# A change to a kernel

A Trainium2 kernel in raw Bass. Each change is traced through the code before it is run; then its result is given, and at the end why.

## The inputs

From the reference program:

~~~python
D_MODEL = 1024
BATCH = 1
SEQ = 128
DEPTH = 1
DEC_BATCH = 1
DEC_SEQ = 1024
PAST_LEN = 256
GRID_W = 64
MIX_WIDTH = D_MODEL
POOL_WIDTH = MIX_WIDTH // 4
POOL_WINDOWS = (2, 4, 8, 16)
N_POOL_GROUPS = len(POOL_WINDOWS)
POOL_GROUP = POOL_WIDTH // N_POOL_GROUPS
NA_WIDTH = MIX_WIDTH // 2
NA_HEAD_DIM = 64
NA_HEADS = NA_WIDTH // NA_HEAD_DIM
NA_ROWS = 8
NA_COLS = 16
Q_BLOCK = 128
DN_WIDTH = MIX_WIDTH - POOL_WIDTH - NA_WIDTH
DN_HEAD_DIM = 64
DN_HEADS = DN_WIDTH // DN_HEAD_DIM
DN_CONV = 4
DN_CHUNK = 64
N_EXPERTS = 16
N_EXPERT_GROUPS = 4
EXPERTS_PER_GROUP = N_EXPERTS // N_EXPERT_GROUPS
TOP_K = 2
D_EXPERT = 512
IN_SIZES = (POOL_WIDTH, NA_WIDTH, NA_WIDTH, NA_WIDTH, 3 * DN_WIDTH, DN_WIDTH, 2 * DN_HEADS, 2 * DN_HEADS)
IN_WIDTH = sum(IN_SIZES)
EPS = 1e-6
F32 = jnp.float32
kernel_name = 'hybrid_pool_natten_deltanet_moe_diffusion_step'
~~~

The reference program's inputs, by name, type and shape:

~~~text
x_prompt: float32 [1, 128, 1024]
x_sample: float32 [1, 1024, 1024]
cache_na_k: float32 [1, 1, 8, 256, 64]
cache_na_v: float32 [1, 1, 8, 256, 64]
state_dn: float32 [1, 1, 2, 4, 64, 64]
c: float32 [1, 1024]
c_ctx: float32 [1024]
norm1_g: float32 [1, 1024]
norm2_g: float32 [1, 1024]
w_ada: float32 [1, 1024, 6144]
b_ada: float32 [1, 6144]
w_in: float32 [1, 1024, 2832]
w_out: float32 [1, 1024, 1024]
w_pool: float32 [1, 4, 64, 64]
pool_scale: float32 [1, 256]
q_norm_g: float32 [1, 64]
k_norm_g: float32 [1, 64]
rpb: float32 [1, 8, 15, 31]
dn_conv_w: float32 [1, 4, 768]
dn_a_log: float32 [1, 2, 4]
dn_dt_bias: float32 [1, 2, 4]
dn_norm_g: float32 [1, 64]
w_router: float32 [1024, 16]
b_router: float32 [16]
w_gate: float32 [1, 16, 1024, 512]
w_up: float32 [1, 16, 1024, 512]
w_down: float32 [1, 16, 512, 1024]
~~~

## The kernel

This version passes the check below. Parts that the changes do not touch are left out, as marked.

~~~python
import concourse.bass as bass
# ... lines 2 to 7 stand in the diff
P = 128
D = 1024
KD = D // P
CTX, LAT = 128, 1024
N_TOK = CTX + LAT
NT = N_TOK // P
# ... lines 14 to 17 left out
PAST = 256
N_EXP, GRP, TOP = 16, 4, 2
FF = 512
EPS = 1e-6
NEG = -1e30
GRID = 64
RPB_W = 31
RPB_REP = 66
RPB_ROW = RPB_REP * RPB_W
POOL_PAD = 8
POOL_CTX = POOL_PAD
POOL_LAT = POOL_CTX + CTX + POOL_PAD
POOL_ROW = POOL_LAT + LAT + POOL_PAD
CONV_CTX = 1
# ... lines 32 to 37 stand in the diff
COL_Q = COL_POOL + POOL_W
COL_K = COL_Q + NA_W
COL_V = COL_K + NA_W
COL_DN = COL_V + NA_W
COL_Z = COL_DN + 3 * DN_W
CST = {}
_at = 0
for _name, _n in (("ident", P), ("tri_f", P), ("tri_b", P), ("block", P), ("strict_f", P), ("strict_b", P),
                  ("level_f", 6 * P), ("level_b", 6 * P), ("colmask", GRID), ("before", P), ("ones", P),
                  ("grid16", 16), ("token", NT), ("over_id", OVER)):
    CST[_name] = (_at, _n)
    _at += _n
CST_W = _at
# ... lines 51 to 56 stand in the diff
        n = 1
        for x in shape:
            n *= x
        assert at + n <= s.WORDS, (at, n)
        v = arena[:, at:at + n]
        if len(shape) == 2:
            v = v.rearrange("p (a b) -> p a b", a=shape[0])
# ... lines 64 to 69 stand in the diff
    s.ident, s.tri_f, s.tri_b, s.block = cst("ident"), cst("tri_f"), cst("tri_b"), cst("block")
    s.strict_f, s.strict_b = cst("strict_f"), cst("strict_b")
    s.level_f, s.level_b = cst("level_f", 6, P), cst("level_b", 6, P)
    s.colmask, s.before, s.ones = cst("colmask"), cst("before"), cst("ones")
    s.grid16, s.token, s.over_id = cst("grid16"), cst("token"), cst("over_id")
    at = CST_W
    s.mod_a1 = view(at, KD, 2); at += 16
    s.mod_b1 = view(at, KD, 2); at += 16
    s.gain1 = view(at, KD); at += 8
    s.gain2 = view(at, KD); at += 8
# ... lines 80 to 88 left out
    s.silu = view(B, KD, 2)
    s.cond = view(B + 16, KD, 2)
    s.mod = view(B + 32, 6 * D)
    s.ada_ring = [view(B + 32 + 6 * D + i * 4096, KD, 512) for i in range(4)]
    s.b_ada = view(B + 32 + 6 * D + 4 * 4096, 6 * D)
    s.hT = view(B, KD, N_TOK)
# ... lines 95 to 100 left out
    s.w_ring = [view(37876 + 4096 * i, KD * 512) for i in range(2)]
# ... lines 102 to 123 left out
    at = 28516
# ... lines 125 to 138 left out
    at = 37876
# ... lines 140 to 153 left out
    s.w_out = view(21604, KD, D)
# ... lines 155 to 157 left out
    s.h2T = view(27648, KD, N_TOK)
# ... lines 159 to 161 left out
    s.w_router = view(41984, KD, N_EXP)
# ... lines 163 to 165 left out
    at = 52000
# ... lines 167 to 172 left out
    at = 27648
# ... lines 174 to 181 left out
        s.route[name] = view(at, N_EXP); at += N_EXP
    s.over_cmp = view(at, OVER, N_EXP)
    s.we_ring = [view(3072 + 4096 * i, 4096) for i in range(6)]
    s.hg = [view(27648 + 2048 * i, 2, D) for i in range(2)]
    s.hgT = [view(31744 + 2048 * i, KD, CAP) for i in range(2)]
# ... lines 187 to 192 stand in the diff
    s.y_hi = [view(14336 + D * i, D) for i in range(2)]
    s.y_lo = [view(16384 + D * i, D) for i in range(2)]
    s.big_a = view(37876, NT * DN_W)
    s.big_b = view(37876 + NT * DN_W, NT * DN_W)
def stage_modulation(nc, s, d):
    sem = s.sem
    loaded, exp_done = sem("small_loaded"), sem("cond_exp_done")
    ada_in = [sem(f"ada_in{i}") for i in range(4)]
    silu_done, rows_done, copied = sem("silu_done"), sem("mod_rows_done"), sem("mod_rows_copied")
    stored, turned, chain = sem("mod_rows_stored"), sem("mod_turned"), sem("mod_chain")
    w_ada = d["w_ada"][0].rearrange("(k p) n -> p k n", p=P)
    NB = 6 * D // 512
    with nc.Block() as block:
        @block.sync
        def _(sp):
            sp.dma_start(s.cst, d["consts"]).then_inc(loaded, 16)
            with nc.allow_non_contiguous_dma(reason="small vectors onto partitions"):
# ... lines 210 to 212 left out
                for h in range(2):
                    rows = slice(h * HEAD, (h + 1) * HEAD)
                    sp.dma_start(s.qgain[rows, :], d["q_norm_g"].rearrange("a b -> b a")).then_inc(loaded, 16)
                    sp.dma_start(s.kgain[rows, :], d["k_norm_g"].rearrange("a b -> b a")).then_inc(loaded, 16)
# ... lines 217 to 229 left out
        def _(act):
            act.wait_ge(loaded, 16 * 11)
            nc.scalar.activation(s.silu, s.cond, ACT.Silu).then_inc(silu_done, 1)
        @block.vector
        def _(dve):
            nc.vector.memset(s.epsc, EPS)
            for n in range(NB):
# ... lines 237 to 239 left out
                cols = slice(n * 512, (n + 1) * 512)
                nc.vector.tensor_tensor(s.mod[0:2, cols], s.bank[n % 2][0:2, :], s.b_ada[0:2, cols],
# ... lines 242 to 244 left out
            tr = s.bank[2][:, 0:32].rearrange("p (v k c) -> p v k c", v=2, k=KD)
            nc.vector.tensor_copy(s.mod_b1, tr[:, 0])
            for c in range(2):
                nc.vector.scalar_tensor_tensor(s.mod_a1[:, :, c], tr[:, 1, :, c], 1.0, s.gain1, ALU.add, ALU.mult)
        @block.tensor
        def _(pe):
            pe.wait_ge(silu_done, 1)
            for n in range(NB):
# ... lines 253 to 255 left out
                for k in range(KD):
                    mm = nc.tensor.matmul(s.bank[n % 2][0:2, :], s.silu[:, k, :], s.ada_ring[n % 4][:, k, :],
                                          start=(k == 0), stop=(k == KD - 1))
                mm.then_inc(rows_done, 1)
            pe.wait_ge(copied, NB)
            for v in range(2):
                for k in range(KD):
                    at = (v * KD + k) * 2
                    tr = nc.tensor.transpose(s.bank[2][:, at:at + 2], s.mod[0:2, v * D + k * P:v * D + (k + 1) * P],
                                             s.ident[0:2, 0:2])
            tr.then_inc(turned, 1)
def stage_norm1(nc, s, d):
    sem = s.sem
    x_in = [sem(f"x_in{i}") for i in range(NT)]
    squared, std_done, rstd_done = sem("n1_squared"), sem("n1_std_done"), sem("n1_rstd_done")
    xn_ready, turned, act_out, dve_out = sem("xn_ready"), sem("xn_turned"), sem("n1_act_out"), sem("n1_dve_out")
    def place(t):
        return [s.bank[2 * (t % 2)], s.bank[2 * (t % 2) + 1]]
    with nc.Block() as block:
        @block.sync
        def _(sp):
            for t in range(NT):
                src = d["x_prompt"][0] if t == 0 else d["x_sample"][0, (t - 1) * P:t * P, :]
                sp.dma_start(s.x_all[:, t, :], src).then_inc(x_in[t], 16)
        @block.scalar
        def _(act):
# ... lines 282 to 286 left out
            for t in range(NT):
                act.wait_ge(turned, t + 1)
                c = 0 if t == 0 else 1
                for k in range(KD // 2):
                    ps = place(t)[k // 4][:, (k % 4) * P:(k % 4 + 1) * P]
                    nc.scalar.activation(s.hT[:, k, t * P:(t + 1) * P], ps, ACT.Identity, bias=s.mod_b1[:, k, c:c + 1],
                                         scale=s.mod_a1[:, k, c:c + 1]).then_inc(act_out, 1)
        @block.vector
        def _(dve):
# ... lines 296 to 305 left out
            for t in range(NT):
# ... lines 307 to 310 left out
                for k in range(KD // 2, KD):
                    ps = place(t)[k // 4][:, (k % 4) * P:(k % 4 + 1) * P]
                    nc.vector.tensor_scalar(s.hT[:, k, t * P:(t + 1) * P], ps, s.mod_a1[:, k, c:c + 1],
                                            s.mod_b1[:, k, c:c + 1], ALU.mult, ALU.add).then_inc(dve_out, 1)
        @block.tensor
        def _(pe):
            for t in range(NT):
                pe.wait_ge(xn_ready, t + 1)
                if t >= 2:
                    pe.wait_ge(act_out, 4 * (t - 1))
                    pe.wait_ge(dve_out, 4 * (t - 1))
                for k in range(KD):
                    tr = nc.tensor.transpose(place(t)[k // 4][:, (k % 4) * P:(k % 4 + 1) * P],
                                             s.xn_ring[t % 3][:, k * P:(k + 1) * P], s.ident)
                tr.then_inc(turned, 1)
def stage_project(nc, s, d):
    sem = s.sem
# ... lines 328 to 331 left out
    product, act_out, dve_out, padded, v_stored = sem("proj_product"), sem("proj_act_out"), sem("proj_dve_out"), sem("proj_padded"), s.out_sem["v_stored"]
# ... lines 333 to 335 left out
    for g, (col, width, kind) in enumerate(groups):
# ... lines 337 to 357 left out
    with nc.Block() as block:
        @block.sync
        def _(sp):
# ... lines 361 to 365 left out
            sp.wait_ge(act_out, last_v // 2 + 1)
            sp.wait_ge(dve_out, last_v // 2 + 1)
# ... lines 368 to 371 left out
        def _(pool):
# ... lines 373 to 378 left out
            for i in range(OVER):
                pool.dma_start(d["slot_rows"][(N_EXP * CAP) + i * P:(N_EXP * CAP) + (i + 1) * P, :], s.zero_rows).then_inc(rows_zeroed, 16)
            pool.wait_ge(rows_zeroed, 16 * OVER)
        @block.scalar
        def _(act):
            for i in range(0, len(units), 2):
                act.wait_ge(product, i + 1)
                nc.scalar.copy(units[i][3], out_of(i)).then_inc(act_out, 1)
        @block.vector
        def _(dve):
            for i in range(1, len(units), 2):
                dve.wait_ge(product, i + 1)
                nc.vector.tensor_copy(units[i][3], out_of(i)).then_inc(dve_out, 1)
        @block.tensor
        def _(pe):
            for i, (g, wc, (t0, n), _) in enumerate(units):
                if i == 0 or units[i - 1][0] != g:
                    pe.wait_ge(w_loaded[g % 2], 16 * (g // 2 + 1))
                if i >= 4:
                    pe.wait_ge(act_out if i % 2 == 0 else dve_out, (i - 4) // 2 + 1)
# ... lines 399 to 406 left out
                mm.then_inc(product, 1)
def stage_heads(nc, s, d):
    sem = s.sem
    cache_in, gain_in = sem("cache_in"), sem("kgain_row_in")
    squared, summed, std_done, r_done = sem("qk_squared"), sem("qk_summed"), sem("qk_std_done"), sem("qk_r_done")
    scaled, turned, out = sem("qk_scaled"), sem("qk_turned"), sem("qk_out")
# ... lines 413 to 415 left out
    with nc.Block() as block:
        @block.sync
        def _(sp):
            for i in range(2):
                rows = slice(i * P, (i + 1) * P)
                sp.dma_start(s.kc_tm[:, i, :].rearrange("p (h d) -> p h d", h=NA_H),
                             d["cache_na_k"][0, 0, :, rows, :].rearrange("h p d -> p h d")).then_inc(cache_in, 16)
# ... lines 423 to 479 left out
    rows, kh = LAT // GRID, 8
    for i in range(rows // 2):
        first = [min(max(r - kh // 2, 0), rows - kh) for r in (2 * i, 2 * i + 1)]
# ... lines 483 to 487 left out
    sem = s.sem
    bias_in, bias_ready = [sem(f"bias_in{i}") for i in range(2)], sem("bias_ready")
    scored, biased, neg_max, weighted = sem("at_scored"), sem("at_biased"), sem("at_neg_max"), sem("at_weighted")
    turned, act_out, dve_out = sem("at_turned"), sem("at_act_out"), sem("at_dve_out")
# ... lines 492 to 657 left out
    sem = s.sem
    small_in, chain, conv_done, silu_done = sem("dn_small_in"), sem("dn_chain"), sem("conv_done"), sem("conv_silu_done")
    turned, act_out, dve_out = sem("dn_turned"), sem("dn_act_out"), sem("dn_dve_out")
# ... lines 661 to 763 left out
def stage_dn_scan(nc, s, d):
    sem = s.sem
    both = lambda name: [sem(f"{name}_{x}") for x in "fb"]
    state_in, state_out, start = sem("state_in"), s.out_sem["state_out"], sem("dn_start")
    kb_ready, kv_ready, turned, cast, kbt = both("kb_ready"), both("kv_ready"), both("sc_turned"), both("qk_cast"), both("kbt")
# ... lines 769 to 778 left out
    W = 4 * P
# ... lines 780 to 787 left out
    with nc.Block() as block:
# ... lines 789 to 836 left out
        def _(dve):
# ... lines 838 to 845 left out
            for n in range(NT):
# ... lines 847 to 887 left out
                for j in range(2):
                    for r in dirs:
                        c = chunk_order(r)[j]
                        rows, b = slice(c * HEAD, (c + 1) * HEAD), s.bank[4 * r:4 * r + 4]
                        S = (s.S_ctx if n == 0 else s.S_lat)[0:HEAD, r]
# ... lines 893 to 896 left out
                    for r in dirs:
# ... lines 898 to 900 left out
                        S = (s.S_ctx if n == 0 else s.S_lat)[0:HEAD, r]
# ... lines 902 to 910 left out
        def _(pe):
            for n in range(NT):
                for r in dirs:
# ... lines 914 to 925 left out
                    tr.then_inc(turned[r], 1)
# ... lines 927 to 929 left out
                    mm.then_inc(spread[r], 1)
                for r in dirs:
# ... lines 932 to 934 left out
                    for h in range(4):
# ... lines 936 to 938 left out
                        mm = nc.tensor.matmul(b[2][:, cols], s.skT[r][0:HEAD, cols], s.sqT[r][0:HEAD, cols], start=True, stop=True)
                    mm.then_inc(gram[r], 1)
                for m in range(1, 6):
                    for r in dirs:
                        b = s.bank[4 * r:4 * r + 4]
                        pe.wait_ge(inv_ready[r], 6 * n + m)
                        for h in range(4):
                            cols = slice(h * P, (h + 1) * P)
                            mm = nc.tensor.matmul(b[0][:, cols], s.LT[r][:, cols], s.X[r][:, cols], start=True, stop=True)
                        mm.then_inc(y_done[r], 1)
                    for r in dirs:
                        b = s.bank[4 * r:4 * r + 4]
                        pe.wait_ge(y_ready[r], 5 * n + m)
                        for h in range(4):
                            cols = slice(h * P, (h + 1) * P)
                            if m < 5:
                                nc.tensor.matmul(b[1][:, cols], s.Z[r][:, cols], s.Y[r][:, cols], start=True, stop=True)
                            mm = nc.tensor.matmul(b[2][:, cols], s.Y[r][:, cols], s.Z[r][:, cols], start=True, stop=True)
                        mm.then_inc(dxz[r], 1)
                for r in dirs:
# ... lines 959 to 961 left out
                    for h in range(4):
                        cols, hd = slice(h * P, (h + 1) * P), slice(h * HEAD, (h + 1) * HEAD)
                        nc.tensor.matmul(b[0][0:HEAD, cols], s.kg[r][:, hd], s.Z[r][:, cols], start=True, stop=True)
                        mm = nc.tensor.matmul(b[1][:, hd], s.Z[r][:, cols], s.vb[r][:, hd], start=True, stop=True)
                    mm.then_inc(wu_done[r], 1)
                for j in range(2):
                    for r in dirs:
                        c = chunk_order(r)[j]
                        rows, b = slice(c * HEAD, (c + 1) * HEAD), s.bank[4 * r:4 * r + 4]
                        S = (s.S_ctx if n == 0 else s.S_lat)[0:HEAD, r]
# ... lines 972 to 976 left out
                        for h in range(4):
                            hd = slice(h * HEAD, (h + 1) * HEAD)
                            mm = nc.tensor.matmul(b[0][rows, hd], heads(s.swT[r])[0:HEAD, h, rows], S[:, h, :], start=True, stop=True)
                        mm.then_inc(ws_done[r], 1)
                    for r in dirs:
                        c = chunk_order(r)[j]
                        rows, b = slice(c * HEAD, (c + 1) * HEAD), s.bank[4 * r:4 * r + 4]
                        S = (s.S_ctx if n == 0 else s.S_lat)[0:HEAD, r]
# ... lines 985 to 989 left out
                        for h in range(4):
# ... lines 991 to 993 left out
                            mm = nc.tensor.matmul(b[3][0:HEAD, hd], s.kd[r][rows, hd], s.vn[r][rows, hd], start=True, stop=True)
                        mm.then_inc(step_done[r], 1)
def stage_dn_finish(nc, s, d):
    sem = s.sem
# ... lines 998 to 1000 left out
    with nc.Block() as block:
# ... lines 1002 to 1005 left out
        def _(act):
            nc.scalar.activation(s.big_a, s.o_dn.rearrange("p t c -> p (t c)"), ACT.Square).then_inc(squared, 1)
            nc.scalar.activation(s.big_b.rearrange("p (t c) -> p t c", t=NT), s.zba[:, :, 0:DN_W], ACT.Silu).then_inc(z_done, 1)
# ... lines 1009 to 1025 left out
def stage_pool(nc, s, d):
    sem = s.sem
# ... lines 1028 to 1033 left out
    with nc.Block() as block:
# ... lines 1035 to 1060 left out
        def _(pe):
            pe.wait_ge(pooled, 1)
            pe.wait_ge(wp_in, 64)
            for i, (c, (at, _, n)) in enumerate(units):
                for half in range(2):
                    rows = slice(half * HEAD, (half + 1) * HEAD)
                    mm = nc.tensor.matmul(s.bank[i][rows, 0:n], s.w_pool[rows, c, :], s.pooled[rows, c, at:at + n], start=True, stop=True)
                mm.then_inc(mapped, 1)
# ... lines 1069 to 1073 left out
def stage_turn_mix(nc, s, d):
    sem = s.sem
    turned, out = sem("mix_turned"), sem("mix_out")
    with nc.Block() as block:
        @block.tensor
        def _(pe):
            for t in range(NT):
                if t >= 4:
                    pe.wait_ge(out, t - 3)
                for c in range(2):
                    tr = nc.tensor.transpose(s.bank[t % 4][:, c * P:(c + 1) * P], s.o_dn[:, t, c * P:(c + 1) * P], s.ident)
                tr.then_inc(turned, 1)
# ... lines 1086 to 1091 left out
def stage_output(nc, s, d):
    sem = s.sem
    w_in, g_in, x_in = sem("w_out_in"), sem("g1_in"), [sem(f"xr_in{i}") for i in range(2)]
    product, gated, added = sem("out_product"), sem("out_gated"), sem("out_added")
    mix = [s.o_poolT[:, c] for c in range(2)] + [s.o_naT[:, c] for c in range(4)] + [s.o_dnT[:, c] for c in range(2)]
    with nc.Block() as block:
        @block.sync
        def _(sp):
            wv = d["w_out"][0].rearrange("(k p) n -> p k n", p=P)
            for half in range(2):
                sp.dma_start(s.w_out[:, :, half * 512:(half + 1) * 512], wv[:, :, half * 512:(half + 1) * 512]).then_inc(w_in, 16)
            for c in range(2):
                sp.dma_start(s.g1_row[:, c, :], d["mod_rows"][c:c + 1, 2 * D:3 * D].to_broadcast([P, D])).then_inc(g_in, 16)
            for t in range(NT):
                if t >= 2:
                    sp.wait_ge(added, t - 1)
                src = d["x_prompt"][0] if t == 0 else d["x_sample"][0, (t - 1) * P:t * P, :]
                sp.dma_start(s.xr_ring[t % 2], src).then_inc(x_in[t % 2], 16)
        @block.tensor
        def _(pe):
            pe.wait_ge(w_in, 32)
            for t in range(NT):
                if t >= 4:
                    pe.wait_ge(gated, t - 3)
                for half in range(2):
                    for k in range(KD):
                        mm = nc.tensor.matmul(s.bank[2 * (t % 4) + half], mix[k][:, t * P:(t + 1) * P],
                                              s.w_out[:, k, half * 512:(half + 1) * 512], start=(k == 0), stop=(k == KD - 1))
                mm.then_inc(product, 1)
# ... lines 1121 to 1129 left out
def stage_norm2(nc, s, d):
    sem = s.sem
    rows_in, squared, std_done, rstd_done, chain = [sem("n2_" + n) for n in ("in", "sq", "std", "rstd", "chain")]
    a_done, h_half, h_ready, h_stored = sem("n2_a"), sem("n2_half"), sem("h2_ready"), [sem(f"h2_stored{i}") for i in range(3)]
    turned, act_out, dve_out, zeroed = sem("h2_turned"), sem("h2_act_out"), sem("h2_dve_out"), sem("slots_zeroed")
    zero_set = sem("zero_set")
    logits_done = sem("logits_done")
    with nc.Block() as block:
        @block.sync
        def _(sp):
            for c in range(2):
                sp.dma_start(s.b2_row[:, c, :], d["mod_rows"][c:c + 1, 3 * D:4 * D].to_broadcast([P, D])).then_inc(rows_in, 16)
# ... lines 1142 to 1147 stand in the diff
                sp.wait_ge(h_ready, t + 1)
                sp.dma_start(d["h2_rows"][t * P:(t + 1) * P, :], s.h2_ring[t % 3]).then_inc(h_stored[t % 3], 16)
            for i in range(3):
                sp.wait_ge(h_stored[i], 16 * NT // 3)
            sp.wait_ge(zeroed, 16)
        @block.scalar
        def _(act):
# ... lines 1155 to 1158 left out
            for t in range(NT):
                act.wait_ge(turned, t + 1)
                nc.scalar.copy(s.h2T[:, 0:4, t * P:(t + 1) * P], s.bank[2 * (t % 2)].rearrange("p (a b) -> p a b", a=4)).then_inc(act_out, 1)
        @block.vector
        def _(dve):
# ... lines 1164 to 1181 left out
            for t in range(NT):
# ... lines 1183 to 1185 left out
                nc.vector.tensor_copy(s.h2T[:, 4:8, t * P:(t + 1) * P],
                                      s.bank[2 * (t % 2) + 1].rearrange("p (a b) -> p a b", a=4)).then_inc(dve_out, 1)
        @block.tensor
        def _(pe):
            for t in range(NT):
                pe.wait_ge(h_ready, t + 1)
                if t >= 2:
                    pe.wait_ge(act_out, t - 1)
                    pe.wait_ge(dve_out, t - 1)
                for k in range(KD):
                    tr = nc.tensor.transpose(s.bank[2 * (t % 2) + k // 4][:, (k % 4) * P:(k % 4 + 1) * P],
                                             s.h2_ring[t % 3][:, k * P:(k + 1) * P], s.ident)
                tr.then_inc(turned, 1)
            pe.wait_ge(act_out, NT)
            pe.wait_ge(dve_out, NT)
            pe.wait_ge(rows_in, 96)
            for t in range(NT):
                for k in range(KD):
                    mm = nc.tensor.matmul(s.bank[4][:, t * N_EXP:(t + 1) * N_EXP], s.h2T[:, k, t * P:(t + 1) * P],
                                          s.w_router[:, k, :], start=(k == 0), stop=(k == KD - 1))
            mm.then_inc(logits_done, 1)
def stage_route(nc, s, d):
    sem = s.sem
# ... lines 1209 to 1211 left out
    with nc.Block() as block:
# ... lines 1213 to 1236 left out
        def _(dve):
# ... lines 1238 to 1266 left out
            nc.vector.nop().then_inc(mask_ready, 1)
# ... lines 1268 to 1280 left out
            for k in range((N_TOK - CAP + P - 1) // P):
                link(nc.vector.tensor_scalar(R["o16"], R["total"], CAP + k * P + 0.5, None, ALU.is_gt))
                tt(R["over"], R["over"], R["o16"], ALU.add)
            link(nc.vector.tensor_tensor_scan(R["cum"], s.ones[:, 0:N_EXP], R["over"], 0.0, ALU.mult, ALU.add))
            tt(R["o16"], R["cum"], R["over"], ALU.subtract)
            link(nc.vector.tensor_scalar(R["o16"], R["o16"], float(P), float((N_EXP - 1) * CAP), ALU.mult, ALU.add))
            tt(R["o16"], R["o16"], s.grid16, ALU.subtract)
            link(nc.vector.tensor_scalar(R["tmp"], R["slot"], CAP - 0.5, None, ALU.is_gt))
# ... lines 1289 to 1294 left out
            tt(R["lo"], R["lo"], R["hi"], ALU.subtract)
# ... lines 1296 to 1298 left out
            nc.vector.nop().then_inc(slots_ready, 1)
# ... lines 1300 to 1302 left out
            tt(R["rank"], R["weight"], R["rank"], ALU.subtract)
            link(nc.vector.tensor_reduce(s.w_lo, t16(R["rank"]), AX.X, ALU.add))
            ex = R["rank"][:, 0:OVER].rearrange("p (a b) -> p a b", b=1)
            wide = s.over_cmp
            link(nc.vector.tensor_tensor(wide, R["cum"].unsqueeze(1).to_broadcast([P, OVER, N_EXP]),
                                         s.over_id.unsqueeze(2).to_broadcast([P, OVER, N_EXP]), ALU.is_le))
            link(nc.vector.tensor_reduce(R["tmp"][:, 0:OVER], wide, AX.X, ALU.add))
# ... lines 1310 to 1443 stand in the diff
    FB = FF // P
    Wv = [s.we_ring[j].rearrange("p (k n) -> p k n", n=(FF, FF, D)[j]) for j in range(3)]
    kinds = ("w_gate", "w_up", "w_down")
    sem = s.sem
    idx_in, w_in, rows_in, turned, out = sem("fu_idx"), sem("fu_w"), sem("fu_rows"), sem("fu_turned"), sem("fu_out")
    gate_up, silu_done, hid_ready, down, y_ready, stored = [sem("fu_" + n) for n in ("gate_up", "silu", "hid", "down", "y", "stored")]
    counted = [idx_in, w_in, turned, out, gate_up, silu_done, hid_ready, down, y_ready, stored]
    with nc.If(n_over > 0):
        with nc.Fori(0, OVER) as o:
            with nc.Block() as block:
                @block.sync
                def _(sp):
                    with nc.allow_non_contiguous_dma(reason="one token number per slot"):
                        sp.dma_start(s.further_idx, d["slot_token"][bass.ds(first + o * P, P), :]).then_inc(idx_in, 16)
                    e = sp.value_load(s.over_table[0:1, bass.ds(o, 1)], min_val=0, max_val=N_EXP - 1)
                    for j, kind in enumerate(kinds):
                        src = d[kind][0].rearrange("e (k p) n -> p (e k) n", p=P)
                        k = src.shape[1] // N_EXP
                        sp.dma_start(Wv[j], src[:, bass.ds(e * k, k), :]).then_inc(w_in, 16)
                    sp.wait_ge(y_ready, 4)
                    sp.dma_start(d["slot_rows"][bass.ds(first + o * P, P), :], s.y_ring[0]).then_inc(stored, 16)
                    sp.wait_ge(stored, 16)
                @block.gpsimd
                def _(pool):
                    pool.wait_ge(idx_in, 16)
                    nc.gpsimd.indirect_dma_start(out=s.hg[0][:, 0, :], out_offset=None, in_=d["h2_rows"],
# ... lines 1470 to 1472 left out
                def _(pe):
                    pe.wait_ge(rows_in, o * 16 + 16)
                    for k in range(KD):
                        tr = nc.tensor.transpose(s.bank[k // 4][:, (k % 4) * P:(k % 4 + 1) * P], s.hg[0][:, 0, k * P:(k + 1) * P], s.ident)
                    tr.then_inc(turned, 1)
                    pe.wait_ge(out, 2)
                    pe.wait_ge(w_in, 48)
                    for f in range(FB):
                        for j in range(2):
                            for k in range(KD):
                                mm = nc.tensor.matmul(s.bank[2 + f][:, j * P:(j + 1) * P], Wv[j][:, k, f * P:(f + 1) * P],
                                                      s.hgT[0][:, k, 0:P], start=(k == 0), stop=(k == KD - 1))
                        mm.then_inc(gate_up, 1)
                    pe.wait_ge(hid_ready, FB)
                    for half in range(2):
                        for f in range(FB):
                            mm = nc.tensor.matmul(s.bank[6 + half], s.hid[0][:, f, 0:P], Wv[2][:, f, half * 512:(half + 1) * 512],
                                                  start=(f == 0), stop=(f == FB - 1))
                    mm.then_inc(down, 1)
                @block.scalar
                def _(act):
                    act.wait_ge(turned, 1)
                    for half in range(2):
                        nc.scalar.copy(s.hgT[0][:, 4 * half:4 * half + 4, 0:P], s.bank[half].rearrange("p (a b) -> p a b", a=4)).then_inc(out, 1)
                    for f in range(FB):
                        act.wait_ge(gate_up, f + 1)
                        nc.scalar.activation(s.further_gate[:, f, :], s.bank[2 + f][:, 0:P], ACT.Silu).then_inc(silu_done, 1)
                @block.vector
                def _(dve):
                    for f in range(FB):
                        dve.wait_ge(silu_done, f + 1)
                        nc.vector.tensor_tensor(s.hid[0][:, f, 0:P], s.further_gate[:, f, :], s.bank[2 + f][:, P:2 * P], ALU.mult).then_inc(hid_ready, 1)
                    dve.wait_ge(down, 1)
                    for half in range(2):
                        nc.vector.tensor_copy(s.y_ring[0][:, half * 512:(half + 1) * 512], s.bank[6 + half]).then_inc(y_ready, 2)
# ... lines 1508 to 1511 left out
def stage_combine(nc, s, d):
    sem = s.sem
    g_in, in_hi, in_lo = sem("g2_in"), [sem(f"y_hi{i}") for i in range(2)], [sem(f"y_lo{i}") for i in range(2)]
    chain, ready, stored = sem("cb_chain"), sem("y_ready"), s.out_sem["y_out"]
    with nc.Block() as block:
        @block.sync
        def _(sp):
            for c in range(2):
                sp.dma_start(s.g2_row[:, c, :], d["mod_rows"][c:c + 1, 5 * D:6 * D].to_broadcast([P, D])).then_inc(g_in, 16)
            for t in range(NT):
                sp.wait_ge(ready, t + 1)
                dst = d["out_y_prompt"][0] if t == 0 else d["out_y_sample"][0, (t - 1) * P:t * P, :]
                sp.dma_start(dst, s.x1[:, t, :]).then_inc(stored, 16)
# ... lines 1525 to 1578 left out
def pool_counts():
    import numpy as np
    out = np.ones((P, 2, POOL_ROW), np.float32)
    for g, win in enumerate((2, 4, 8, 16)):
        for at, n in ((POOL_CTX, CTX), (POOL_LAT, LAT)):
# ... lines 1584 to 1590 left out
IN_SHAPES = {
    "x_prompt": (1, CTX, D), "x_sample": (1, LAT, D), "cache_na_k": (1, 1, NA_H, PAST, HEAD),
    "cache_na_v": (1, 1, NA_H, PAST, HEAD), "state_dn": (1, 1, 2, DN_H, HEAD, HEAD), "c": (1, D), "c_ctx": (D,),
    "norm1_g": (1, D), "norm2_g": (1, D), "w_ada": (1, D, 6 * D), "b_ada": (1, 6 * D), "w_in": (1, D, IN_W),
    "w_out": (1, D, D), "w_pool": (1, 4, HEAD, HEAD), "pool_scale": (1, POOL_W), "q_norm_g": (1, HEAD),
    "k_norm_g": (1, HEAD), "dn_conv_w": (1, 4, 3 * DN_W), "dn_a_log": (1, 2, DN_H), "dn_dt_bias": (1, 2, DN_H),
    "dn_norm_g": (1, HEAD), "w_router": (D, N_EXP), "b_router": (N_EXP,), "w_gate": (1, N_EXP, D, FF),
    "w_up": (1, N_EXP, D, FF), "w_down": (1, N_EXP, FF, D),
}
def declare(nc, inputs):
# ... lines 1601 to 1606 left out
    for name, a in own.items():
        a = np.ascontiguousarray(a)
        arrays[f"in_{name}"] = a
        d[name] = nc.dram_tensor(f"in_{name}", a.shape, F32, kind="ExternalInput").ap()
    outs = [("out_y_prompt", (1, CTX, D)), ("out_y_sample", (1, LAT, D)), ("out_k", (1, 1, NA_H, CTX, HEAD)),
            ("out_v", (1, 1, NA_H, CTX, HEAD)), ("out_state", (1, 1, 2, DN_H, HEAD, HEAD))]
    for name, shape in outs:
        d[name] = nc.dram_tensor(name, shape, F32, kind="ExternalOutput").ap()
    d["rpb_rows"] = nc.dram_tensor("rpb_rows", (NA_H * 15, RPB_ROW), F32).ap()
    d["mod_rows"] = nc.dram_tensor("mod_rows", (2, 6 * D), F32).ap()
    d["h2_rows"] = nc.dram_tensor("h2_rows", (N_TOK, D), F32).ap()
    d["slot_token"] = nc.dram_tensor("slot_token", (SLOTS, 1), U32).ap()
# ... lines 1619 to 1624 stand in the diff
    s.bank = [psum[:, 512 * i:512 * (i + 1)] for i in range(8)]
    s.pair = [psum[:, 1024 * i:1024 * (i + 1)] for i in range(4)]
    return arrays, d, [n for n, _ in outs], s
def run_stage(nc, s, d, stage):
    held = []
    def sem(name):
        held.append(nc.alloc_semaphore(name))
        return held[-1]
    s.sem = sem
# ... lines 1634 to 1645 left out
~~~

## The check

Each version is built for the chip and then run in the instruction-level simulator with its race detector on. The run must end, and the outputs must be finite and agree with the reference within bounds. A version can fail by a data race, a semaphore race, a deadlock, NaN or inf, wrong values, a read of memory that it has not written, or a refusal by the build. The simulator fills memory that was never written with NaN and refuses most reads of bytes that still belong to an earlier tile.

## Change 1, to the kernel above

~~~diff
--- before.py
+++ after.py
@@ -2,6 +2,7 @@
 from concourse import mybir
 F32 = mybir.dt.float32
 U32 = mybir.dt.uint32
+F32R = mybir.dt.float32r
 ALU = mybir.AluOpType
 ACT = mybir.ActivationFunctionType
 AX = mybir.AxisListType
@@ -32,6 +33,8 @@
 CONV_LAT = CONV_CTX + CTX + 2 + 1
 CONV_ROW = CONV_LAT + LAT + 2
 CAP = 256
+UNITS = 6
+UNIT_X, UNIT_H = 7, 6
 OVER = (2 * N_TOK - 2 * CAP) // P
 SLOTS = N_EXP * CAP + OVER * P
 COL_POOL = 0
@@ -51,6 +54,7 @@
 class Store:
     pass
 def views(nc, s):
+    base = (nc.sbuf_base + 31) // 32 * 32
     arena = nc.alloc_sbuf_tensor("arena", [P, s.WORDS], F32)
     s.arena = arena
     def view(at, *shape):
@@ -64,6 +68,12 @@
         elif len(shape) == 3:
             v = v.rearrange("p (a b c) -> p a b c", a=shape[0], b=shape[1])
         return v
+    def parts(name, at, *shape):
+        n = 1
+        for x in shape:
+            n *= x
+        v = nc.alloc_sbuf_tensor_at(name, [P, n], F32R, offset=base + 4 * at)[:, :]
+        return v.rearrange("p (a b) -> p a b", a=shape[0]) if len(shape) == 2 else v
     s.view = view
     s.cst = view(0, CST_W)
     cst = lambda name, *shape: view(CST[name][0], *(shape or (CST[name][1],)))
@@ -187,6 +197,16 @@
     s.hid = [view(35840 + 1024 * i, 4, CAP) for i in range(2)]
     s.sg = [view(37888 + 256 * i, CAP) for i in range(2)]
     s.y_ring = [view(38400 + 1024 * i, D) for i in range(3)]
+    s.unit_x = [view(3072 + 2048 * i, 2048) for i in range(UNIT_X)]
+    s.unit_low = [parts(f"unit_low{i}", 3072 + 2048 * i, 2048) for i in range(UNIT_X)]
+    s.unit_high = [parts(f"unit_high{i}", 17408 + 2048 * i, 2048) for i in range(UNIT_H)]
+    s.hg_rows = view(29696, 2, D)
+    s.hgT_high = parts("hgT_high", 31744, KD, CAP)
+    s.hgT_low = parts("hgT_low", 33792, KD, CAP)
+    s.hid_high = parts("hid_high", 35840, 4, CAP)
+    s.hid_low = parts("hid_low", 36864, 4, CAP)
+    s.hid_whole = [view(38400 + 256 * i, CAP) for i in range(2)]
+    s.y_rows = [view(38912 + 1024 * i, D) for i in range(3)]
     s.further_gate = view(41472, 4, P)
     s.further_idx = view(41984, 1).bitcast(U32)
     s.g2_row = view(12288, 2, D)
@@ -1142,6 +1162,8 @@
                 sp.dma_start(s.a2_row[:, c, :], d["mod_rows"][c:c + 1, 4 * D:5 * D].to_broadcast([P, D])).then_inc(rows_in, 16)
             sp.dma_start(s.n2_row, d["norm2_g"].to_broadcast([P, D])).then_inc(rows_in, 16)
             sp.dma_start(s.w_router, d["w_router"].rearrange("(k p) e -> p k e", p=P)).then_inc(rows_in, 16)
+            for j in range(UNIT_X):
+                load_unit(sp, s, d, j)
             sp.wait_ge(zero_set, 1)
             sp.dma_start(d["slot_token"].rearrange("(p a) b -> p (a b)", p=P), s.zero_slots).then_inc(zeroed, 16)
             for t in range(NT):
@@ -1310,134 +1332,196 @@
             link(nc.vector.tensor_scalar(R["tmp"][:, 0:OVER], R["tmp"][:, 0:OVER], float(N_EXP - 1), None, ALU.min))
             nc.vector.tensor_copy(s.over_table[:, 0:OVER], R["tmp"][:, 0:OVER])
             nc.vector.tensor_copy(s.over_table[:, OVER:OVER + 1], R["cum"][:, N_EXP - 1:N_EXP])
+def unit_source(d, j):
+    e, half = j // UNITS, (j % UNITS) // 2 % 2
+    kind = ("w_gate", "w_up", "w_gate", "w_up", "w_down", "w_down")[j % UNITS]
+    if kind == "w_down":
+        half = j % 2
+    src = d[kind][0, e].rearrange("(k p) n -> p k n", p=P)
+    k = src.shape[1] // 2
+    return src[:, half * k:(half + 1) * k, :]
+def load_unit(sp, s, d, j):
+    src = unit_source(d, j)
+    sp.dma_start(s.unit_x[j % UNIT_X].rearrange("p (k n) -> p k n", n=src.shape[2]), src).then_inc(s.unit_in[j % UNIT_X], 16)
 def stage_experts(nc, s, d):
     sem = s.sem
-    w_in = [sem(f"we_in{i}") for i in range(6)]
-    gathered, turned, act_out, dve_out = [sem(f"gathered{i}") for i in range(2)], sem("hg_turned"), sem("hg_act_out"), sem("hg_dve_out")
-    gate_up, silu_done, hid_ready, down_done = sem("gate_up"), sem("hid_silu"), sem("hid_ready"), sem("down_done")
+    high_done, low_done, unit_used = sem("unit_high"), sem("unit_low"), sem("unit_used")
+    gathered, turned, rows_high, rows_low = sem("gathered"), sem("hg_turned"), sem("rows_high"), sem("rows_low")
+    gate_up, silu_done, hid_done = sem("gate_up"), sem("hid_silu"), sem("hid_done")
+    hid_high, hid_low, down_done = sem("hid_high"), sem("hid_low"), sem("down_done")
     y_act, y_dve, y_stored = sem("y_act"), sem("y_dve"), [sem(f"y_stored{i}") for i in range(3)]
-    kinds = ("w_gate", "w_up", "w_down")
-    FB = FF // P
-    def place(e, j):
-        return (3 * e + j) % 6
+    FB, KH = FF // P, KD // 2
+    N_UNITS = UNITS * N_EXP
+    def high(j, n):
+        return s.unit_high[j % UNIT_H].rearrange("p (k n) -> p k n", n=n)
+    def low(j, n):
+        return s.unit_low[j % UNIT_X].rearrange("p (k n) -> p k n", n=n)
     with nc.Block() as block:
         @block.sync
         def _(sp):
-            for e in range(N_EXP):
-                for j, kind in enumerate(kinds):
-                    if e >= 2:
-                        if kind == "w_down":
-                            sp.wait_ge(down_done, 2 * (e - 1))
-                        else:
-                            sp.wait_ge(gate_up, FB * (e - 1))
-                    src = d[kind][0, e].rearrange("(k p) n -> p k n", p=P)
-                    dst = s.we_ring[place(e, j)].rearrange("p (k n) -> p k n", n=src.shape[2])
-                    sp.dma_start(dst, src).then_inc(w_in[place(e, j)], 16)
+            for j in range(UNIT_X, N_UNITS):
+                sp.wait_ge(unit_used, j - UNIT_X + 1)
+                load_unit(sp, s, d, j)
         @block.gpsimd
         def _(pool):
             for e in range(N_EXP):
-                if e >= 2:
-                    pool.wait_ge(turned, 2 * (e - 1))
+                if e >= 1:
+                    pool.wait_ge(turned, 2 * e)
                 for i in range(2):
-                    nc.gpsimd.indirect_dma_start(out=s.hg[e % 2][:, i, :], out_offset=None, in_=d["h2_rows"],
+                    nc.gpsimd.indirect_dma_start(out=s.hg_rows[:, i, :], out_offset=None, in_=d["h2_rows"],
                                                  in_offset=bass.IndirectOffsetOnAxis(ap=s.slot_idx[:, 2 * e + i:2 * e + i + 1], axis=0)
-                                                 ).then_inc(gathered[e % 2], 16)
+                                                 ).then_inc(gathered, 16)
         @block.scalar
         def _(act):
+            def split(j):
+                if j >= N_UNITS:
+                    return
+                act.wait_ge(s.unit_in[j % UNIT_X], 16 * (j // UNIT_X + 1))
+                if j >= UNIT_H:
+                    act.wait_ge(unit_used, j - UNIT_H + 1)
+                nc.scalar.copy(s.unit_high[j % UNIT_H], s.unit_x[j % UNIT_X]).then_inc(high_done, 1)
             def turned_out(e):
                 for i in range(2):
                     act.wait_ge(turned, 2 * e + i + 1)
-                    if e >= 2:
-                        act.wait_ge(gate_up, FB * (e - 1))
-                    nc.scalar.copy(s.hgT[e % 2][:, 0:4, i * P:(i + 1) * P], s.bank[0].rearrange("p (a b) -> p a b", a=4)).then_inc(act_out, 1)
+                    for b in range(2):
+                        nc.scalar.copy(s.hgT_high[:, 4 * b:4 * b + 4, i * P:(i + 1) * P],
+                                       s.bank[2 * i + b].rearrange("p (a b) -> p a b", a=4)).then_inc(rows_high, 1)
+            def hid_split(u):
+                act.wait_ge(hid_done, u + 1)
+                nc.scalar.copy(s.hid_high[:, u % FB, :], s.hid_whole[u % 2]).then_inc(hid_high, 1)
+            split(0)
+            split(1)
             turned_out(0)
             for e in range(N_EXP):
+                for j in range(2, UNITS):
+                    split(UNITS * e + j)
                 for f in range(FB):
                     u = FB * e + f
                     act.wait_ge(gate_up, u + 1)
                     if u >= 2:
-                        act.wait_ge(hid_ready, u - 1)
-                    nc.scalar.activation(s.sg[u % 2], s.bank[2 + u % 2][:, 0:CAP], ACT.Silu).then_inc(silu_done, 1)
+                        act.wait_ge(hid_done, u - 1)
+                    nc.scalar.activation(s.sg[u % 2], s.bank[4 + f][:, 0:CAP], ACT.Silu).then_inc(silu_done, 1)
+                    if f >= 1:
+                        hid_split(u - 1)
+                hid_split(FB * e + FB - 1)
                 if e + 1 < N_EXP:
                     turned_out(e + 1)
+                split(UNITS * (e + 1))
+                split(UNITS * (e + 1) + 1)
                 for i in range(2):
                     v = 2 * e + i
                     act.wait_ge(down_done, v + 1)
                     if v >= 3:
                         act.wait_ge(y_stored[v % 3], 16 * (v // 3))
-                    nc.scalar.copy(s.y_ring[v % 3][:, 0:512], s.bank[4 + 2 * i]).then_inc(y_act, 1)
+                    nc.scalar.copy(s.y_rows[v % 3][:, 0:512], s.bank[2 * i]).then_inc(y_act, 1)
                     act.wait_ge(y_act, v + 1)
                     act.wait_ge(y_dve, v + 1)
-                    act.dma_start(d["slot_rows"][v * P:(v + 1) * P, :], s.y_ring[v % 3]).then_inc(y_stored[v % 3], 16)
+                    act.dma_start(d["slot_rows"][v * P:(v + 1) * P, :], s.y_rows[v % 3]).then_inc(y_stored[v % 3], 16)
             for i in range(3):
                 act.wait_ge(y_stored[i], 16 * len(range(i, 2 * N_EXP, 3)))
         @block.vector
         def _(dve):
+            def split(j):
+                if j >= N_UNITS:
+                    return
+                dve.wait_ge(high_done, j + 1)
+                nc.vector.tensor_tensor(s.unit_low[j % UNIT_X], s.unit_x[j % UNIT_X], s.unit_high[j % UNIT_H].bitcast(F32), ALU.subtract).then_inc(low_done, 1)
             def turned_out(e):
                 for i in range(2):
-                    dve.wait_ge(turned, 2 * e + i + 1)
-                    if e >= 2:
-                        dve.wait_ge(gate_up, FB * (e - 1))
-                    nc.vector.tensor_copy(s.hgT[e % 2][:, 4:8, i * P:(i + 1) * P], s.bank[1].rearrange("p (a b) -> p a b", a=4)).then_inc(dve_out, 1)
+                    for b in range(2):
+                        dve.wait_ge(rows_high, 4 * e + 2 * i + b + 1)
+                        cols = slice(i * P, (i + 1) * P)
+                        nc.vector.tensor_tensor(s.hgT_low[:, 4 * b:4 * b + 4, cols], s.bank[2 * i + b].rearrange("p (a b) -> p a b", a=4),
+                                                s.hgT_high[:, 4 * b:4 * b + 4, cols].bitcast(F32), ALU.subtract).then_inc(rows_low, 1)
+            def hid_split(u):
+                dve.wait_ge(hid_high, u + 1)
+                nc.vector.tensor_tensor(s.hid_low[:, u % FB, :], s.hid_whole[u % 2], s.hid_high[:, u % FB, :].bitcast(F32),
+                                        ALU.subtract).then_inc(hid_low, 1)
+            split(0)
+            split(1)
             turned_out(0)
             for e in range(N_EXP):
+                for j in range(2, UNITS):
+                    split(UNITS * e + j)
                 for f in range(FB):
                     u = FB * e + f
                     dve.wait_ge(silu_done, u + 1)
-                    if e >= 2 and f == 0:
-                        dve.wait_ge(down_done, 2 * (e - 1))
-                    nc.vector.tensor_tensor(s.hid[e % 2][:, f, :], s.sg[u % 2], s.bank[2 + u % 2][:, CAP:2 * CAP], ALU.mult).then_inc(hid_ready, 1)
+                    if u >= 2:
+                        dve.wait_ge(hid_low, u - 1)
+                    nc.vector.tensor_tensor(s.hid_whole[u % 2], s.sg[u % 2], s.bank[4 + f][:, CAP:2 * CAP], ALU.mult).then_inc(hid_done, 1)
+                    if f >= 1:
+                        hid_split(u - 1)
+                hid_split(FB * e + FB - 1)
                 if e + 1 < N_EXP:
                     turned_out(e + 1)
+                split(UNITS * (e + 1))
+                split(UNITS * (e + 1) + 1)
                 for i in range(2):
                     v = 2 * e + i
                     dve.wait_ge(down_done, v + 1)
                     if v >= 3:
                         dve.wait_ge(y_stored[v % 3], 16 * (v // 3))
-                    nc.vector.tensor_copy(s.y_ring[v % 3][:, 512:1024], s.bank[5 + 2 * i]).then_inc(y_dve, 1)
+                    nc.vector.tensor_copy(s.y_rows[v % 3][:, 512:1024], s.bank[2 * i + 1]).then_inc(y_dve, 1)
         @block.tensor
         def _(pe):
+            def three(out, w, x, first, last):
+                nc.tensor.matmul(out, w[0], x[0], start=first, stop=False)
+                nc.tensor.matmul(out, w[0], x[1], start=False, stop=False)
+                return nc.tensor.matmul(out, w[1], x[0], start=False, stop=last)
             def turn(e):
+                pe.wait_ge(gathered, 32 * (e + 1))
                 for i in range(2):
-                    v = 2 * e + i
-                    if i == 0:
-                        pe.wait_ge(gathered[e % 2], 32 * (e // 2 + 1))
-                    if v >= 1:
-                        pe.wait_ge(act_out, v)
-                        pe.wait_ge(dve_out, v)
+                    if e >= 1:
+                        pe.wait_ge(y_act, 2 * (e - 1) + i + 1)
+                        pe.wait_ge(y_dve, 2 * (e - 1) + i + 1)
                     for k in range(KD):
-                        tr = nc.tensor.transpose(s.bank[k // 4][:, (k % 4) * P:(k % 4 + 1) * P], s.hg[e % 2][:, i, k * P:(k + 1) * P], s.ident)
+                        tr = nc.tensor.transpose(s.bank[2 * i + k // 4][:, (k % 4) * P:(k % 4 + 1) * P],
+                                                 s.hg_rows[:, i, k * P:(k + 1) * P], s.ident)
                     tr.then_inc(turned, 1)
+            def gate_up_half(e, h):
+                j = UNITS * e + 2 * h
+                pe.wait_ge(low_done, j + 2)
+                order = [(k, f) for k in range(KH) for f in range(FB)] if h == 0 else [(k, f) for f in range(FB) for k in range(KH)]
+                for k, f in order:
+                    for w in range(2):
+                        cols = slice(f * P, (f + 1) * P)
+                        kk = h * KH + k
+                        mm = three(s.bank[4 + f][:, w * CAP:(w + 1) * CAP], (high(j + w, FF)[:, k, cols], low(j + w, FF)[:, k, cols]),
+                                   (s.hgT_high[:, kk, :], s.hgT_low[:, kk, :]), (kk, w) == (0, 0), (kk, w) == (KD - 1, 1))
+                    if h == 1 and k == KH - 1:
+                        mm.then_inc(gate_up, 1)
+                nc.tensor.nop().then_inc(unit_used, 2)
+            def down(e):
+                j = UNITS * e + 4
+                pe.wait_ge(low_done, j + 2)
+                for i in range(2):
+                    rows = slice(i * P, (i + 1) * P)
+                    if e + 1 < N_EXP:
+                        pe.wait_ge(rows_low, 4 * (e + 1) + 2 * (i + 1))
+                    elif e >= 1:
+                        pe.wait_ge(y_act, 2 * (e - 1) + i + 1)
+                        pe.wait_ge(y_dve, 2 * (e - 1) + i + 1)
+                    for f in range(FB):
+                        if i == 0:
+                            pe.wait_ge(hid_high, FB * e + f + 1)
+                            pe.wait_ge(hid_low, FB * e + f + 1)
+                        for half in range(2):
+                            cols = slice(half * 512, (half + 1) * 512)
+                            mm = three(s.bank[2 * i + half], (s.hid_high[:, f, rows], s.hid_low[:, f, rows]),
+                                       (high(j + f // 2, D)[:, f % 2, cols], low(j + f // 2, D)[:, f % 2, cols]), f == 0, f == FB - 1)
+                    mm.then_inc(down_done, 1)
+                nc.tensor.nop().then_inc(unit_used, 2)
             turn(0)
             for e in range(N_EXP):
-                pe.wait_ge(act_out, 2 * e + 2)
-                pe.wait_ge(dve_out, 2 * e + 2)
-                W = [s.we_ring[place(e, j)].rearrange("p (k n) -> p k n", n=(FF, FF, D)[j]) for j in range(3)]
-                for j in range(2):
-                    pe.wait_ge(w_in[place(e, j)], 16 * (e // 2 + 1))
-                for f in range(FB):
-                    u = FB * e + f
-                    if u >= 2:
-                        pe.wait_ge(hid_ready, u - 1)
-                    for j in range(2):
-                        for k in range(KD):
-                            mm = nc.tensor.matmul(s.bank[2 + u % 2][:, j * CAP:(j + 1) * CAP], W[j][:, k, f * P:(f + 1) * P],
-                                                  s.hgT[e % 2][:, k, :], start=(k == 0), stop=(k == KD - 1))
-                    mm.then_inc(gate_up, 1)
+                pe.wait_ge(rows_high, 4 * (e + 1))
+                pe.wait_ge(rows_low, 4 * (e + 1))
+                if e >= 1:
+                    pe.wait_ge(hid_done, FB * e)
+                gate_up_half(e, 0)
+                gate_up_half(e, 1)
                 if e + 1 < N_EXP:
                     turn(e + 1)
-                pe.wait_ge(w_in[place(e, 2)], 16 * (e // 2 + 1))
-                pe.wait_ge(hid_ready, FB * (e + 1))
-                for i in range(2):
-                    v = 2 * e + i
-                    if e >= 1:
-                        pe.wait_ge(y_act, v - 1)
-                        pe.wait_ge(y_dve, v - 1)
-                    for half in range(2):
-                        for f in range(FB):
-                            mm = nc.tensor.matmul(s.bank[4 + 2 * i + half], s.hid[e % 2][:, f, i * P:(i + 1) * P],
-                                                  W[2][:, f, half * 512:(half + 1) * 512], start=(f == 0), stop=(f == FB - 1))
-                    mm.then_inc(down_done, 1)
+                down(e)
 def stage_further(nc, s, d):
     n_over = nc.values_load(s.over_table[0:1, OVER:OVER + 1], min_val=0, max_val=OVER)
     first = N_EXP * CAP
@@ -1619,6 +1703,7 @@
     d["slot_rows"] = nc.dram_tensor("slot_rows", (SLOTS, D), F32).ap()
     s = Store()
     s.out_sem = {name: nc.alloc_semaphore(name) for name in ("v_stored", "kn_stored", "state_out", "y_out")}
+    s.unit_in = [nc.alloc_semaphore(f"unit_in{i}") for i in range(UNIT_X)]
     s.WORDS = 53120
     views(nc, s)
     psum = nc.alloc_psum_tensor("psum", [P, 8 * 512], F32)
~~~

### Trace

1. The diff, hunk by hunk.
 - Adds the `F32R` dtype, and `UNITS = 6`, `UNIT_X, UNIT_H = 7, 6`.
 - `views`: adds `base` and the helper `parts`, which allocates F32R tensors at arena addresses.
 - New views: `unit_x`/`unit_low` share 7 slots, `unit_high` has 6, plus `hg_rows`, `hgT_high/low`, `hid_high/low`, `hid_whole`, `y_rows`.
 - `stage_norm2`: SP prefetches units 0 to 6 on `unit_in`.
 - `stage_experts`: all five queues are rewritten. Banks 0-3 now hold both transposes and down products; banks 4-7 hold gate/up.
 - `declare`: seven semaphores `unit_in`.

2. Do the new views overlap each other? `unit_x` covers words 3072 to 17408 and `unit_high` 17408 to 29696. `hg_rows` ends at 31744, `hgT_high` at 33792, `hgT_low` at 35840, `hid_high` at 36864, `hid_low` at 37888. `sg` ends at 38400, `hid_whole` at 38912, `y_rows` at 41984. They are disjoint, apart from the intended `unit_x`/`unit_low` alias. `further_gate` at 41472 lies in `y_rows[2]`, but it is used in a later stage, after ACT's final `y_stored` waits.

3. Does the prefetch hit a live norm2 buffer? Words 3072 to 17408 are written during norm2 and remain in use through routing. `h2T` begins at 27648 and `w_router` at 41984. The places of `h2_ring`, `zero_slots` and `x1` are in omitted lines, so this stays undecided. The `rows_in` target of 96 still counts six DMAs (2+2+1+1), because the prefetch uses other semaphores.

4. Do `unit_in` waits mix increments? Unit 7 reuses slot 0 after `sp.wait_ge(unit_used, 1)`. Reaching that value required unit 0 to be loaded, split and multiplied, so ACT had already passed `unit_in[0] >= 16`. Unit 7 then waits for 32. The last unit is 95, slot 4, with a target of 16*14 = 224, and slot 4 has 14 loads (4, 11, ..., 95). The counts are unambiguous.

5. Is `unit_used` a completion signal? It comes from `nc.tensor.nop().then_inc(unit_used, 2)`, with no wait on the preceding matmuls. The Trainium skill's page "PSUM — Partial Sum Buffer" says that an increment on a trailing nop can fire while the matmul is in flight. After the h = 0 half of expert 0, unit 7's DMA into `unit_x[0]` needs only 1, and ACT's write of `unit_high[0]` for unit 6 also needs only 1. The DMA overwrites `unit_low[0]`, which the last matmuls may still be reading. This is a possible data race, dependent on how far the matmuls lag the nop. It is kept for ranking.

6. Accumulation in banks 4-7. Gate occupies columns 0-255 and up 256-511 of one bank. `start` is true only for (kk, w) = (0, 0), in the first of the three products. That clears the whole bank's written-bits, so up's first matmul finds its bits clear and overwrites. Later products add. `PSUM — Partial Sum Buffer` allows this idiom for disjoint columns. For each f, the order over k preserves this in both halves. No fault appears here.

7. First transposes, e = 0. `turn(0)` waits `gathered >= 32`, skips the y waits, fills banks 0,1 and then 2,3, and brings `turned` to 2. ACT copies four times, so `rows_high` = 4; DVE follows, so `rows_low` = 4. Each DVE read of a bank waits for ACT's copy of that bank. PE's `rows_high >= 4` and `rows_low >= 4` are met.

8. Gate/up of expert 0. ACT and DVE split units 0 to 5 without needing `unit_used`, because `j >= UNIT_H` is false. `low_done` reaches 6. PE passes `low_done >= 2` and then 4, and `gate_up` reaches 4. ACT and DVE perform the four hidden blocks and reach `turned_out(1)`, where ACT waits `turned >= 2*1+0+1 = 3`.

9. Can PE supply that third `turned`? After `gate_up_half(0, 1)` the loop calls `turn(1)`, then `down(0)`. Inside `turn(1)`, `gathered >= 64` is met because Pool needed only `turned >= 2`. Then e >= 1 holds and PE executes `pe.wait_ge(y_act, 2 * (e - 1) + i + 1)` with e = 1, i = 0, which is `y_act >= 1`.

10. Who raises `y_act`? Its only increment is ACT's `nc.scalar.copy(s.y_rows[v % 3][:, 0:512], s.bank[2 * i]).then_inc(y_act, 1)`. For v = 0 that stands after `act.wait_ge(down_done, 1)`, and later in ACT's program than `turned_out(1)`. `down_done` is raised only in `down(0)`, which PE issues after `turn(1)`. So PE waits for `y_act` 1, which needs ACT to pass `turned >= 3`, which needs PE to finish the first block of `turn(1)`.

11. Might the index instead name an older expert? Inside `turn`, e is the expert being transposed. The value 2*(e-1)+i+1 is the count after block i of expert e-1. When `turn(e+1)` runs in iteration e, that is expert e itself, whose down product has not been issued. The same expression in `down(e)` names the preceding expert, but there the argument is one lower. Even if ACT ran ahead, `down(0)` needs `rows_low >= 6`, which comes from `turned_out(1)`. The cycle cannot be broken by timing.

12. Remaining places. DVE stops at `rows_high >= 5` in `turned_out(1)`, behind ACT. Pool stops before expert 2 at `turned >= 4`. SP can load units 7 to 10, since `unit_used` is 4, and then stops at `unit_used >= 5`. Every queue is held. `hid_whole` reuse waits on `hid_low`, and `hgT_high` reuse follows a transpose completed after the gate/up matmuls, since matmuls complete in program order. The fp32r operands are written under F32R names by ACT and DVE.

13. Weighing. The nop race of step 5 depends on how completion is modelled and on timing. The cycle of steps 9 and 10 is met in the first expert iteration on every schedule. The forecast is a hang, with PE on `y_act >= 1` and ACT on `turned >= 3`.

Verdict before the run: it deadlocks (chance of passing: 2 in 100).

### Result

The version failed with a data race.

~~~text
RaceCondition: Single-core race (core 0)
WRITE(arena) without proper synchronization with prior op READ(unit_low0_49) which is PE instruction #4388, but this WRITE is only synchronized with PE instructions through #4385. The current op is SDMA packets on HWDGE queue of SP (qSPDynamicHW) engines 0,1,2,3,4,5,6,7,8,9,10,11,12,13,14,15 (#118 on engine 0).
Prior Instruction I-12401 :  PE Matmult out=[dt.float32@psum_set+2048:[[4096, 128], [1, 256]]] in=[dt.float32r@hgT_high_62_set:[[2048, 128], [1, 256]], dt.float32r@unit_low0_49_set:[[2048, 128], [1, 128]]] start_tensor_calc=False stop_tensor_calc=False tile_size=(128, 128) tile_position=(0, 0) 
Current Instruction I-10464 :  SP DMACopy wait:S[unit_used]>=1 out=[dt.float32@arena_set+3072:[[53120, 128], [512, 4], [1, 512]]] in=[dt.float32@in_w_up_set+524288:[[512, 128], [65536, 4], [1, 512]]] queue=qSPDynamicHW mode=Copy oob_is_err=True cce_op=AluOpType.bypass single_packet=False ant_dge_precooked=True  update:S[unit_in0]+=16
~~~

## Trying a fix

Step 5 found it: unit 7's SP DMA passes `unit_used>=1` with nothing ordering it after PE #4388's read of `unit_low0`; synchronization reaches only #4385. Both nops need completed matmuls before incrementing. Separately, steps 9 and 10 hold: `turn` must count the expert before the preceding one.

~~~diff
--- before.py
+++ after.py
@@ -1472,7 +1472,7 @@
                 pe.wait_ge(gathered, 32 * (e + 1))
                 for i in range(2):
-                    if e >= 1:
-                        pe.wait_ge(y_act, 2 * (e - 1) + i + 1)
-                        pe.wait_ge(y_dve, 2 * (e - 1) + i + 1)
+                    if e >= 2:
+                        pe.wait_ge(y_act, 2 * (e - 2) + i + 1)
+                        pe.wait_ge(y_dve, 2 * (e - 2) + i + 1)
                     for k in range(KD):
                         tr = nc.tensor.transpose(s.bank[2 * i + k // 4][:, (k % 4) * P:(k % 4 + 1) * P],
@@ -1491,5 +1491,9 @@
                     if h == 1 and k == KH - 1:
                         mm.then_inc(gate_up, 1)
-                nc.tensor.nop().then_inc(unit_used, 2)
+                if h == 0:
+                    mm.then_inc(unit_used, 2)
+                else:
+                    pe.wait_ge(gate_up, FB * (e + 1))
+                    nc.tensor.nop().then_inc(unit_used, 2)
             def down(e):
                 j = UNITS * e + 4
@@ -1511,4 +1515,5 @@
                                        (high(j + f // 2, D)[:, f % 2, cols], low(j + f // 2, D)[:, f % 2, cols]), f == 0, f == FB - 1)
                     mm.then_inc(down_done, 1)
+                pe.wait_ge(down_done, 2 * (e + 1))
                 nc.tensor.nop().then_inc(unit_used, 2)
             turn(0)
~~~

The first half increments `unit_used` on its last matmul. The other two nops follow waits for `gate_up` or `down_done`, so each release covers every read. Totals stay at six per expert. `turn(1)` needs no output wait, and `turn(2)` waits for expert 0's copies. The two new PE waits name increments already issued, so they add no cycle. Another fault hidden behind the early stop remains possible, but the recounted queues favour a pass. Chance of passing: 83 in 100.

The patched version passed the check.

The passing run confirms that the patch cures the race: every `unit_used` increment now follows its matmuls' completion (not run on a chip). The `turn` hunk was never tested apart, so the hang it answers is not proven by a run. The patch orders more than needed: PE waits for its own `gate_up` before issuing `turn(e + 1)` and for its own `down_done` before the next expert, and no hazard needs either order. The reuse of `unit_high` is mended too, through the same count.

## Why change 1 failed

The Trainium skill's page "PSUM — Partial Sum Buffer" decides it: an increment attached to a matmul fires on completion, while a sequencer nop is held only until earlier instructions are dispatched. Before the change, SP reused `we_ring` after waits on `gate_up` and `down_done`, both raised by matmuls. In the changed version a chip would be exposed to overwritten weights as well.

The trace in hindsight. Step 13 went wrong, not the search. Step 5 had the nop, the page and the very DMA, then called the race "dependent on how far the matmuls lag the nop". A detector asks whether anything orders the accesses, and nothing does on any schedule. Step 13 then ranked the cycle first without placing the two events: `gate_up_half(e, 0)` and its nop stand before `turn(e + 1)`, and step 12 itself lets SP load units 7 to 10 before everything stops.

The cycle of steps 9 and 10 follows from the code, but was not run to its hang. The patched version lacks it.

Step 4 is false in one word: `unit_used` did not show unit 0 "multiplied", only that its matmuls had been dispatched. Its semaphore counts stand. The read that the message names carries no offset into `unit_low[0]` or `hgT_high`, so it is likely the half's first product with `unit_low[0]`: the nop covers none of the half's reads, the early ones included.

To carry over. When a change frees a buffer through a semaphore on a TensorE nop, treat the reuse as unordered against the matmuls before it unless another wait or an explicit drain covers them. Before ranking that race below a hang, find which of the two comes earlier in the engine's program.
